# A change to a kernel

A Trainium2 kernel in Tile for eight cores. Each change is traced through the code before it is run; then its result is given, and at the end why.

## The inputs

From the reference program:

~~~python
D_MODEL = 1024
BATCH = 1
SEQ = 256
DEPTH = 2
CHUNK = 64
Q_BLOCK = 128
MEM_LEN = 256
GMLP_BLOCK = 128
A_GROUPS = 4
A_CH = 128
A_WIDTH = A_GROUPS * A_CH
B_HEADS = 4
B_HEAD_DIM = 128
B_WIDTH = B_HEADS * B_HEAD_DIM
C_HEADS = 4
C_QK_DIM = 64
C_V_DIM = 2 * C_QK_DIM
C_WIDTH = C_HEADS * C_V_DIM
D_GROUPS = 8
D_WIDTH = 512
CONV_W = 3
EVEN_IN = 2 * A_WIDTH + 3 * B_WIDTH + B_HEADS
ODD_IN = 2 * (2 * C_HEADS * C_QK_DIM) + C_WIDTH + 3 * D_WIDTH
EVEN_MIX = A_WIDTH + B_WIDTH
ODD_MIX = C_WIDTH + D_WIDTH
M_HEADS = 4
M_HEAD_DIM = D_MODEL // M_HEADS
D_FF = 2816
N_EXPERTS = 8
TOP_K = 2
D_FF_EXPERT = 3584
REL_BUCKETS = 32
REL_MAX_DIST = 128
EPS = 1e-6
N_EVEN = (DEPTH + 1) // 2
N_ODD = DEPTH // 2
kernel_name = 'hybrid_streaming_encoder_gmlp_fox_diffattn_shortconv_moe'
~~~

The reference program's inputs, by name, type and shape, before any split over the cores:

~~~text
x: bfloat16 [1, 256, 1024]
mem: bfloat16 [1, 256, 1024]
norm_mix: bfloat16 [2, 1024]
norm_mem_q: bfloat16 [2, 1024]
norm_mem_kv: bfloat16 [2, 1024]
norm_ffn: bfloat16 [2, 1024]
norm_final: bfloat16 [1024]
even_w_in: bfloat16 [1, 1024, 2564]
fox_b_f: bfloat16 [1, 4]
gmlp_v_gain: bfloat16 [1, 512]
gmlp_w_s: bfloat16 [1, 4, 128, 128]
gmlp_b_s: bfloat16 [1, 4, 128]
even_w_out: bfloat16 [1, 1024, 1024]
odd_w_in: bfloat16 [1, 1024, 3072]
diff_lambda_q1: bfloat16 [1, 64]
diff_lambda_k1: bfloat16 [1, 64]
diff_lambda_q2: bfloat16 [1, 64]
diff_lambda_k2: bfloat16 [1, 64]
diff_subln_gain: bfloat16 [1, 512]
conv_w: bfloat16 [1, 3, 512]
odd_w_out: bfloat16 [1, 1024, 1024]
rel_bias: bfloat16 [32, 4]
mem_w_q: bfloat16 [2, 1024, 1024]
mem_w_kv: bfloat16 [2, 1024, 2048]
mem_w_o: bfloat16 [2, 1024, 1024]
ffn_w_gate: bfloat16 [1, 1024, 2816]
ffn_w_up: bfloat16 [1, 1024, 2816]
ffn_w_down: bfloat16 [1, 2816, 1024]
router_w: bfloat16 [1, 1024, 8]
moe_w_gate: bfloat16 [1, 8, 1024, 3584]
moe_w_up: bfloat16 [1, 8, 1024, 3584]
moe_w_down: bfloat16 [1, 8, 3584, 1024]
~~~

## The kernel

This version passes the check below.

~~~python
import math
import ml_dtypes
import numpy as np
import concourse.bass as bass
from concourse import mybir
F32 = mybir.dt.float32
BF = mybir.dt.bfloat16
ACT = mybir.ActivationFunctionType
ALU = mybir.AluOpType
AX = mybir.AxisListType
EPS = 1e-6
NEG = -1.0e30
NWARM = 14
WINDOW = 4
LAM_INIT = 0.8 - 0.6 * math.exp(-0.3)
LNEXP = "natural_log_exp_and_others"
GELU = "gelu_apprx_tanh_and_others"
SILU = "silu_and_others"
GROUPS = [list(range(8))]
ALL8 = ("core_a", "core_b", "hbm")
QUAD = ("core_b", "hbm")
def input_shard_spec():
    return {
        "fox_b_f": (None, QUAD),
        "gmlp_v_gain": (None, QUAD),
        "gmlp_w_s": (None, QUAD, None, None),
        "gmlp_b_s": (None, QUAD, None),
        "diff_subln_gain": (None, QUAD),
        "conv_w": (None, None, QUAD),
        "rel_bias": (None, QUAD),
        "mem_w_q": (None, None, QUAD),
        "mem_w_o": (None, QUAD, None),
        "ffn_w_gate": (None, None, ALL8),
        "ffn_w_up": (None, None, ALL8),
        "ffn_w_down": (None, ALL8, None),
        "moe_w_gate": (None, ALL8, None, None),
        "moe_w_up": (None, ALL8, None, None),
        "moe_w_down": (None, ALL8, None, None),
    }
def rel_bucket_np(rel):
    n_half, max_exact = 16, 8
    ret = np.where(rel > 0, n_half, 0)
    n = np.abs(rel)
    nf = np.maximum(n, 1).astype(np.float32)
    large = max_exact + (
        np.log(nf / np.float32(max_exact)) / np.float32(math.log(128 / max_exact)) * np.float32(n_half - max_exact)
    ).astype(np.int32)
    large = np.minimum(large, n_half - 1)
    return ret + np.where(n < max_exact, n, large)
def const_tables():
    bf = ml_dtypes.bfloat16
    i = np.arange(128)
    k = np.arange(256)
    ident = np.eye(128)
    u0 = (i[:, None] <= k[None, :]).astype(np.float32)
    u1 = (128 + i[:, None] <= k[None, :]).astype(np.float32)
    iota = np.broadcast_to(1.0 + k[None, :], (128, 256))
    shared = np.concatenate([ident, u0, u1, iota], axis=1).astype(bf)
    masks = []
    for s in range(2):
        q = s * 128 + i
        causal = np.where(k[None, :] <= q[:, None], 0.0, NEG)
        chunk = np.where(k[None, :] // 64 <= q[:, None] // 64, 0.0, NEG)
        masks.append(np.concatenate([causal, chunk], axis=1))
    masks = np.concatenate(masks, axis=0).astype(bf)
    rel = np.minimum(np.arange(512) - 255, 255)
    onehot = (rel_bucket_np(rel)[None, :] == np.arange(32)[:, None]).astype(bf)
    return shared, masks, onehot
def kernel(tc, ins, outs):
    nc = tc.nc
    V, A, PE, GP, SP = nc.vector, nc.scalar, nc.tensor, nc.gpsimd, nc.sync
    pid = nc.partition_id()
    half = pid // 4
    g = pid % 4
    shared_np, masks_np, onehot_np = const_tables()
    shared_d = nc.inline_tensor(shared_np, name="c_shared")
    masks_d = nc.inline_tensor(masks_np, name="c_masks")
    onehot_d = nc.inline_tensor(onehot_np, name="c_onehot")
    scratch = nc.dram_tensor("skew", [128, 512], BF)
    pools = []
    def pool(**kw):
        p = tc.tile_pool(**kw)
        pools.append(p)
        return p.__enter__()
    cp = pool(name="const", bufs=1)
    wp = pool(name="w", bufs=19)
    fp = pool(name="fold", bufs=10)
    ap = pool(name="act", bufs=1)
    tp = pool(name="tmp", bufs=2)
    t1 = pool(name="tmp1", bufs=1)
    pa = pool(name="psa", bufs=4, space=bass.MemoryType.PSUM)
    pb = pool(name="psb", bufs=2, space=bass.MemoryType.PSUM)
    last_act = [None]
    def table(name):
        if last_act[0] is None:
            last_act[0] = A.preload_act_table_set(name)
            return
        with tc.issue_after(last_act[0].ins):
            last_act[0] = A.preload_act_table_set(name)
    def act(*args, **kw):
        if last_act[0] is None:
            last_act[0] = A.activation(*args, **kw)
        else:
            with tc.issue_after(last_act[0].ins):
                last_act[0] = A.activation(*args, **kw)
    def disjoint(*insts):
        for i, b in enumerate(insts):
            for a in insts[:i]:
                tc.declare_no_dep(b.ins, a.ins, reason="disjoint columns")
    def wslot(shape):
        return wp.tile(shape, BF, name="w", tag="w")
    def fslot(shape):
        return fp.tile(shape, BF, name="fw", tag="fw")
    def bank(shape, dt=F32):
        return pa.tile(shape, dt, name="pa", tag="pa")
    def wide(shape, dt=F32):
        return pb.tile(shape, dt, name="pb", tag="pb")
    rs_in = [cp.tile([128, 8, 256], BF, name=f"rs_in{i}")[:] for i in range(2)]
    for t in rs_in:
        V.memset(t, 0.0)
    issued = []
    behind = mybir.DependencyInfo(mybir.DependencyClass.Sync, mybir.DependencyReason.DATA)
    def load(out, in_):
        d = SP.dma_start(out, in_)
        if windowed[0] and len(issued) >= WINDOW:
            tc.add_manual_dep(d.ins, issued[-WINDOW].ins.name, behind, reason="loads in flight")
        if gate[0] is not None:
            tc.add_manual_dep(d.ins, gate[0].ins.name, behind, reason="loads behind an exchange")
            gate[0] = None
        issued.append(d)
    gate = [None]
    windowed = [True]
    x_sb = wslot([128, 2, 1024])
    for b in range(2):
        load(x_sb[:, b, :], ins["x"][0, b * 128 : (b + 1) * 128, :])
    cst = cp.tile([128, 896], BF, name="cst")
    A.dma_start(cst[:], shared_d[:])
    ident, u0, u1, iota = cst[:, 0:128], cst[:, 128:384], cst[:, 384:640], cst[:, 640:896]
    x_own = ap.tile([32, 1024], BF, name="x_own")
    load(x_own[:], ins["x"][0, bass.ds(pid * 32, 32), :])
    stack = ap.tile([32, 128], BF, name="stack")
    A.dma_start(stack[0:16, :], ins["norm_mix"][:, :].rearrange("l (k p) -> (l k) p", p=128))
    A.dma_start(stack[16:32, :], ins["norm_mem_kv"][:, :].rearrange("l (k p) -> (l k) p", p=128))
    stack2 = ap.tile([45, 128], BF, name="stack2")
    GP.dma_start(stack2[0:16, :], ins["norm_mem_q"][:, :].rearrange("l (k p) -> (l k) p", p=128))
    GP.dma_start(stack2[40:41, :], ins["gmlp_v_gain"][:, :])
    GP.dma_start(stack2[16:32, :], ins["norm_ffn"][:, :].rearrange("l (k p) -> (l k) p", p=128))
    GP.dma_start(stack2[32:40, :], ins["norm_final"][:].rearrange("(k p) -> k p", p=128))
    GP.dma_start(stack2[41:42, :], ins["diff_subln_gain"][:, :])
    GP.dma_start(stack2[42:45, :], ins["conv_w"][0])
    msk = cp.tile([128, 512], BF, name="msk")
    load(msk[:], masks_d[bass.ds(half * 128, 128), :])
    def col_slice(w, off):
        return w.rearrange("(k p) n -> p k n", p=128)[:, :, bass.ds(off, 128)]
    ew = ins["even_w_in"][0]
    w0a, w0b, w0c = wslot([128, 8, 2, 128]), wslot([128, 8, 2, 128]), wslot([128, 8, 128])
    load(w0b[:, :, 0, :], col_slice(ew, 512 + g * 128))
    load(w0a[:, :, 0, :], col_slice(ew, g * 128))
    load(w0c[:], col_slice(ew, 1536 + g * 128))
    load(w0a[:, :, 1, :], col_slice(ew, 1024 + g * 128))
    load(w0b[:, :, 1, :], col_slice(ew, 2048 + g * 128))
    wf = cp.tile([128, 8, 4], BF, name="wf")
    A.dma_start(wf[:], ew.rearrange("(k p) n -> p k n", p=128)[:, :, 2560:2564])
    bf_b = cp.tile([128, 1], BF, name="bf_b")
    A.dma_start(bf_b[:], ins["fox_b_f"][:, :].to_broadcast([128, 1]))
    ws_sb = ap.tile([128, 128], BF, name="ws_sb")
    A.dma_start(ws_sb[:], ins["gmlp_w_s"][0, 0])
    bs_b = cp.tile([128, 128], BF, name="bs_b")
    GP.dma_start(bs_b[:], ins["gmlp_b_s"][0].to_broadcast([128, 128]))
    mem_sb = wslot([128, 2, 1024])
    load(mem_sb[:], ins["mem"][0].rearrange("(b p) d -> p b d", p=128))
    def load_rows(src_of):
        t = wslot([128, 2, 1024])
        for j in range(2):
            load(t[:, j, :], src_of(j))
        return t
    def load_out_w(w):
        return load_rows(lambda j: w[bass.ds(j * 512 + g * 128, 128), :])
    def load_xattn(l):
        wq, wk, wv = wslot([128, 8, 256]), wslot([128, 8, 256]), wslot([128, 8, 256])
        kv = ins["mem_w_kv"][l].rearrange("(k p) n -> p k n", p=128)
        for h in range(2):
            load(wk[:, 4 * h : 4 * h + 4, :], kv[:, 4 * h : 4 * h + 4, bass.ds(g * 256, 256)])
        for h in range(2):
            load(wv[:, 4 * h : 4 * h + 4, :], kv[:, 4 * h : 4 * h + 4, bass.ds(1024 + g * 256, 256)])
        q = ins["mem_w_q"][l].rearrange("(k p) n -> p k n", p=128)
        for h in range(2):
            load(wq[:, 4 * h : 4 * h + 4, :], q[:, 4 * h : 4 * h + 4, :])
        wo = load_rows(lambda j: ins["mem_w_o"][l, j * 128 : (j + 1) * 128, :])
        return wq, wk, wv, wo
    wout0 = load_out_w(ins["even_w_out"][0])
    wq0, wk0, wv0, wo0 = load_xattn(0)
    fg = ins["ffn_w_gate"][0].rearrange("(k p) n -> p k n", p=128)
    fu = ins["ffn_w_up"][0].rearrange("(k p) n -> p k n", p=128)
    fm = [(0, 128), (128, 128), (256, 96)]
    wgu = []
    for off, m in fm:
        t = wslot([128, 2, 8, m])
        load(t[:, 0], fg[:, :, off : off + m])
        load(t[:, 1], fu[:, :, off : off + m])
        wgu.append(t)
    fd = ins["ffn_w_down"][0]
    wd_a = load_rows(lambda j: fd[j * 128 : (j + 1) * 128, :])
    wd_b = wslot([96, 1024])
    load(wd_b[:], fd[256:352, :])
    lamt = cp.tile([128, 4, 64], BF, name="lamt")
    for n, nm in enumerate(["diff_lambda_q1", "diff_lambda_k1", "diff_lambda_q2", "diff_lambda_k2"]):
        GP.dma_start(lamt[:, n, :], ins[nm][:, :].to_broadcast([128, 64]))
    oh_sb = ap.tile([32, 512], BF, name="oh_sb")
    GP.dma_start(oh_sb[:], onehot_d[:])
    rel_sb = cp.tile([32, 1], BF, name="rel_sb")
    GP.dma_start(rel_sb[:], ins["rel_bias"][:, :])
    wr = cp.tile([128, 8, 8], BF, name="wr")
    GP.dma_start(wr[:], ins["router_w"][0].rearrange("(k p) n -> p k n", p=128))
    mg = ins["moe_w_gate"][0, 0].rearrange("(k p) n -> p k n", p=128)
    mu = ins["moe_w_up"][0, 0].rearrange("(k p) n -> p k n", p=128)
    md = ins["moe_w_down"][0, 0]
    moe_tiles = {}
    def load_moe(i):
        j, w = i // 3, i % 3
        alloc = fslot if 18 <= i < 26 else wslot
        if w < 2:
            src = (mg, mu)[w]
            t = alloc([128, 8, 256])
            for h in range(2):
                load(t[:, 4 * h : 4 * h + 4, :], src[:, 4 * h : 4 * h + 4, j * 256 : (j + 1) * 256])
        else:
            t = alloc([128, 2, 1024])
            for r in range(2):
                load(t[:, r, :], md[(2 * j + r) * 128 : (2 * j + r + 1) * 128, :])
        moe_tiles[i] = t
    next_moe = [0]
    def load_moe_upto(n):
        while next_moe[0] < n:
            load_moe(next_moe[0])
            next_moe[0] += 1
    eps_t = cp.tile([128, 1], F32, name="eps_t")
    V.memset(eps_t[:], EPS)
    last_act[0] = A.preload_act_table_set(LNEXP)
    ones = cp.tile([128, 128], BF, name="ones")
    V.memset(ones[:], 1.0)
    gT = cp.tile([128, 77], F32, name="gT")
    def load_gains(src, off):
        n = src.shape[0]
        st_ps = bank([128, n], BF)
        PE.transpose(st_ps[:], src[:], ident[0:n, 0:n])
        V.tensor_copy(gT[:, off : off + n], st_ps[:])
    order = tc.manual_schedule(engines={mybir.EngineType.PE})
    order.__enter__()
    load_gains(stack, 0)
    rs_rv = [cp.tile([128, 8, 256], BF, name=f"rs_rv{i}")[:] for i in range(2)]
    ag = [cp.tile([128, 8, 8, 32], BF, name=f"ag_rv{i}")[:] for i in range(2)]
    ag_rv = ag[0]
    xn_lo = cp.tile([128, 8, 32], BF, name="xn_lo")
    ident32 = cp.tile([128, 128], F32, name="ident32")
    V.tensor_copy(ident32[:], ident)
    xT = cp.tile([128, 8, 32], F32, name="xT")
    xn = cp.tile([128, 8, 32], BF, name="xn")
    def gain(i, ntok):
        return gT[:, i * 8 : i * 8 + 8].unsqueeze(2).to_broadcast([128, 8, ntok])
    def rstd_from(ssq, n, name):
        r = tp.tile(list(ssq.shape), F32, name=name + "_r")
        act(r[:], ssq, ACT.Ln, bias=eps_t[0 : ssq.shape[0]], scale=1.0 / n)
        act(r[:], r[:], ACT.Exp, scale=-0.5)
        return r
    def rows_rstd(src, name):
        ssq = tp.tile([128, 2], F32, name=name + "_ssq")
        for b in range(2):
            junk = t1.tile([128, 1024], BF, name="junk", tag="junk")
            A.activation(junk[:], src[:, b, :], ACT.Square, accum_out=ssq[:, b : b + 1])
        return rstd_from(ssq[:], 1024, name)
    def rows_to_free(r, name):
        rb = t1.tile([128, 2, 128], F32, name="rb", tag="rb")
        ps = bank([128, 256])
        for b in range(2):
            V.tensor_scalar(rb[:, b, :], ones[:], r[:, b : b + 1], None, ALU.mult)
            PE.matmul(ps[:, b * 128 : (b + 1) * 128], rb[:, b, :], ident32[:], start=True, stop=True)
        t = ap.tile([128, 256], F32, name=name)
        V.tensor_copy(t[:], ps[:])
        return t
    def transpose_gain(src, dsts, first):
        for b in range(2):
            lo_eng = V if first else GP
            ps = wide([128, 8, 128], BF)
            for k in range(8):
                PE.transpose(ps[:, k, :], src[:, b, k * 128 : (k + 1) * 128], ident)
            bs = slice(b * 128, (b + 1) * 128)
            for hi, lo, gi in dsts:
                for ks in (slice(0, 4), slice(4, 8)):
                    x32 = tp.tile([128, 4, 128], F32, name="x32", tag="x32")
                    V.tensor_tensor(x32[:], ps[:, ks, :], gain(gi, 128)[:, ks, :], ALU.mult)
                    A.copy(hi[:, ks, bs], x32[:])
                    lo_eng.tensor_tensor(lo[:, ks, bs], x32[:], hi[:, ks, bs], ALU.subtract)
    xhl = [fslot([128, 8, 256]), fslot([128, 8, 256])]
    transpose_gain(x_sb, [(xhl[0], xhl[1], 0)], True)
    warm = bank([128, 512])
    for i in range(NWARM):
        PE.matmul(warm[:], ident, cst[:, 128:640], start=True, stop=True)
    xr = rows_rstd(x_sb, "x")
    xrB = rows_to_free(xr, "xrB")
    xo_ps = bank([128, 8, 32], BF)
    for k in range(8):
        PE.transpose(xo_ps[:, k, :], x_own[:, k * 128 : (k + 1) * 128], ident[0:32, 0:32])
    V.tensor_copy(xT[:], xo_ps[:])
    def own_tokens(src, name):
        t = tp.tile([128, 8, 128], BF, name="own", tag="own")
        V.tensor_copy(t[:], src[:, :, bass.ds(half * 128, 128)])
        return t
    def own_from_ag():
        t = tp.tile([128, 8, 128], BF, name="own", tag="own")
        V.tensor_copy(
            t[:].rearrange("p k (r t) -> p r k t", r=4), ag_rv[:, bass.ds(half * 4, 4), :, :]
        )
        return t
    def softmax_rows(lg, scale=None):
        nmx = tp.tile([128, 1], F32, name="nmx")
        V.tensor_reduce(nmx[:], lg, AX.X, ALU.max, negate=True)
        e = tp.tile([128, 256], F32, name="e", tag="e")
        ssum = tp.tile([128, 1], F32, name="ssum")
        if scale is None:
            act(e[:], lg, ACT.Exp, bias=nmx[:], accum_out=ssum[:])
        else:
            V.tensor_tensor(nmx[:], nmx[:], scale[:], ALU.mult)
            act(e[:], lg, ACT.Exp, scale=scale[:], bias=nmx[:], accum_out=ssum[:])
        r = tp.tile([128, 1], F32, name="rsm")
        V.reciprocal(r[:], ssum[:])
        return e, r
    def transpose_p(p):
        ps = bank([128, 2, 128], BF)
        for b in range(2):
            PE.transpose(ps[:, b, :], p[:, b * 128 : (b + 1) * 128], ident)
        pT = tp.tile([128, 2, 128], BF, name="pT", tag="pT")
        V.tensor_copy(pT[:], ps[:])
        return pT
    def emit_partial(pairs, hl=False):
        ps = wide([128, 8, 128])
        for n in range(8):
            for j, (w, y) in enumerate(pairs):
                PE.matmul(ps[:, n, :], w[:, n * 128 : (n + 1) * 128], y, start=(j == 0), stop=(j == len(pairs) - 1))
        own = bass.ds(half * 4, 4)
        da, db = [t[:, own, :].rearrange("p s (n t) -> p n s t", n=8) for t in rs_in]
        src = ps[:].rearrange("p n (s t) -> p n s t", s=4)
        lo, hi = slice(0, 4), slice(4, 8)
        if hl:
            A.copy(da[:, lo], src[:, lo])
            A.copy(da[:, hi], src[:, hi])
            V.tensor_tensor(db[:, lo], src[:, lo], da[:, lo], ALU.subtract)
            V.tensor_tensor(db[:, hi], src[:, hi], da[:, hi], ALU.subtract)
        else:
            a = V.tensor_copy(da[:, lo], src[:, lo])
            b = A.copy(da[:, hi], src[:, hi])
            disjoint(a, b)
    ccm = tc.collective(
        replica_groups=GROUPS, sems=15, shared_outs=[t.rearrange("p r f -> p (r f)") for t in rs_rv] + [t.rearrange("p r k t -> p (r k t)") for t in ag]
    )
    cc = ccm.__enter__()
    sem_i = [0]
    def next_sem():
        s = cc.sems[sem_i[0]]
        sem_i[0] += 1
        return s
    def busy(n):
        ps = bank([128, 512])
        for i in range(n):
            PE.matmul(ps[:], ident, cst[:, 128:640], start=True, stop=True)
    def reduce_scatter(src, quad, hl=False, pieces=0, raw=None, keep_busy=True):
        parts = rs_in if hl else [src]
        waits = []
        for t, rv in zip(parts, rs_rv):
            s = next_sem()
            waits.append((s, cc.remote_dma_broadcast_einops(rv, t, remote_sem=s, rearrange="R p S f -> S p R f"), rv))
        for s, inc, rv in waits:
            cc.wait_inc(s, inc, acquire=[rv])
        fill(pieces)
        if pieces == 0 and keep_busy:
            busy(7)
        ps = bank([128, 256])
        if quad:
            todo = [rv[:, bass.ds(half * 4 + i, 1), :] for rv in rs_rv[: len(parts)] for i in range(4)]
        else:
            todo = [rs_rv[0][:, i, :] for i in range(8)]
        for i, t in enumerate(todo):
            PE.matmul(ps[:], ident, t, start=(i == 0), stop=(i == len(todo) - 1))
        xflat = xT[:].rearrange("p k t -> p (k t)")
        if raw is not None:
            V.tensor_tensor(raw, ps[:], xflat, ALU.add)
        V.tensor_tensor(xflat, ps[:], xflat, ALU.add)
        if hl:
            V.tensor_tensor(xn_lo[:].rearrange("p k t -> p (k t)"), xflat, raw, ALU.subtract)
    def norm_own(gi, out, lo=None):
        sq = t1.tile([128, 8, 32], BF, name="sq", tag="sq")
        A.activation(sq[:], xT[:], ACT.Square)
        ps = bank([128, 32])
        for k in range(8):
            PE.matmul(ps[:], ones[:], sq[:, k, :], start=(k == 0), stop=(k == 7))
        xg = t1.tile([128, 8, 32], F32, name="xg", tag="xg")
        V.tensor_tensor(xg[:], xT[:], gain(gi, 32), ALU.mult)
        r = rstd_from(ps[:], 1024, "n")
        rb = r[:].unsqueeze(1).to_broadcast([128, 8, 32])
        if len(out.shape) == 4:
            V.tensor_tensor(
                out,
                xg[:].rearrange("p (i k) t -> p i k t", i=4),
                r[:].unsqueeze(1).unsqueeze(1).to_broadcast([128, 4, 2, 32]),
                ALU.mult,
            )
        elif lo is None:
            V.tensor_tensor(out, xg[:], rb, ALU.mult)
        else:
            V.tensor_tensor(xg[:], xg[:], rb, ALU.mult)
            V.tensor_copy(out, xg[:])
            V.tensor_tensor(lo, xg[:], out, ALU.subtract)
    def all_gather(dst=None, src=None, pieces=0, keep_busy=True, hl=False):
        jobs = [(dst, src)]
        if src is None:
            jobs = list(zip([t.rearrange("p r k t -> p r (k t)") for t in ag], [t[:].rearrange("p k t -> p (k t)") for t in (xn, xn_lo)]))
            jobs = jobs[: 2 if hl else 1]
        waits = []
        for d, t in jobs:
            s = next_sem()
            waits.append((s, cc.remote_dma_broadcast_einops(d, t, remote_sem=s, repeat="R p f -> S p R f"), d))
        for s, inc, d in waits:
            gate[0] = cc.wait_inc(s, inc, acquire=[d])
        fill(pieces)
        if pieces == 0 and keep_busy:
            busy(8)
    def boundary(src, quad, gi, in_rs=0, in_ag=0):
        reduce_scatter(src, quad, pieces=in_rs)
        norm_own(gi, xn[:])
        all_gather(pieces=in_ag)
    def tok_all(k):
        return ag_rv[:, :, k, :]
    def full_from_ag():
        t = fslot([128, 8, 256])
        for b in range(2):
            (V.tensor_copy, A.copy)[b](
                t[:, :, b * 128 : (b + 1) * 128].rearrange("p k (r t) -> p r k t", r=4),
                ag_rv[:, 4 * b : 4 * b + 4, :, :],
            )
        return t
    def acc_hl(out, pairs):
        n = len(pairs)
        for i, (a, b) in enumerate(pairs):
            PE.matmul(out, a, b, start=(i == 0), stop=(i == n - 1))
    folded = []
    work = [None]
    def fill(n=99):
        for _ in range(n):
            if next(work[0], 0) == 0:
                return
    mrB = []
    late = []
    partial1 = []
    def mem_fold(l):
        if l == 1:
            mT.append([fslot([128, 8, 256]) for i in range(2)])
            transpose_gain(mem_sb, [(mT[1][0], mT[1][1], 3)], False)
        kf = tp.tile([128, 2, 256], F32, name="kf", tag="kf")
        kT = ap.tile([128, 2, 2, 256], BF, name="kT")
        vT = ap.tile([128, 2, 256], BF, name="vT")
        mrB2 = mrB[0][:].unsqueeze(1).to_broadcast([128, 2, 256])
        yield
        wq, wk, wv, wo = late if l else (wq0, wk0, wv0, wo0)
        ps = bank([128, 2, 256])
        for h in range(2):
            if h:
                yield
            acc_hl(ps[:, h, :], [(wk[:, k, h * 128 : (h + 1) * 128], t[:, k, :]) for t in mT[l] for k in range(8)])
        V.tensor_tensor(kf[:], ps[:], mrB2, ALU.mult)
        A.copy(kT[:, 0], kf[:])
        V.tensor_tensor(kT[:, 1], kf[:], kT[:, 0], ALU.subtract)
        ps = bank([128, 2, 256])
        yield
        for h in range(2):
            if h:
                yield
            acc_hl(ps[:, h, :], [(wv[:, k, h * 128 : (h + 1) * 128], mT[l][0][:, k, :]) for k in range(8)])
        V.tensor_tensor(vT[:], ps[:], mrB2, ALU.mult)
        wqT = fslot([128, 2, 8, 128])
        for h in range(2):
            yield
            tps = wide([128, 8, 128], BF)
            for k in range(8):
                PE.transpose(tps[:, k, :], wq[:, k, h * 128 : (h + 1) * 128], ident)
            A.copy(wqT[:, h], tps[:])
        fa = [fslot([128, 8, 256]) for i in range(2)]
        for k2 in range(4):
            yield
            ps = bank([128, 2, 256])
            for k in range(2):
                acc_hl(ps[:, k, :], [(wqT[:, h, 2 * k2 + k, :], kT[:, i, h, :]) for h in range(2) for i in range(2)])
            for k in range(2):
                kk = 2 * k2 + k
                gk = gq[:, l * 8 + kk : l * 8 + kk + 1]
                A.mul(fa[0][:, kk, :], ps[:, k, :], gk)
                V.scalar_tensor_tensor(fa[1][:, kk, :], ps[:, k, :], gk, fa[0][:, kk, :], ALU.mult, ALU.subtract)
        partial1[:] = [fa, None]
        fb = fslot([128, 2, 1024])
        for b in range(2):
            yield
            ps = wide([128, 2, 512])
            for n in range(2):
                acc_hl(
                    ps[:, n, :],
                    [(vT[:, h, b * 128 : (b + 1) * 128], wo[:, h, n * 512 : (n + 1) * 512]) for h in range(2)],
                )
            A.copy(fb[:, b, :].rearrange("p (n f) -> p n f", n=2), ps[:])
        folded.append((fa, fb))
    def cross_attention(fold, xs):
        fa, fb = fold
        terms = [(x[:, k, :], f[:, k, :]) for x, f in zip((xs[0], xs[0], xs[-1]), (fa[0], fa[1], fa[0])) for k in range(8)]
        if len(xs) == 1:
            terms = terms[:16]
        sq = t1.tile([128, 8, 128], BF, name="junk", tag="junk")
        A.activation(sq[:], xs[0][:], ACT.Square)
        lg = bank([128, 256])
        acc_hl(lg[:], terms)
        ss = bank([128, 1])
        acc_hl(ss[:], [(sq[:, k, :], ones[:, 0:1]) for k in range(8)])
        e, r = softmax_rows(lg[:], rstd_from(ss[:], 1024, "q"))
        p = tp.tile([128, 256], BF, name="p", tag="p")
        V.tensor_scalar_mul(p[:], e[:], r[:])
        fill(1 if len(xs) > 1 else 99)
        pT = transpose_p(p)
        if len(xs) == 1:
            fa, fb = folded[1]
        emit_partial([(fb[:, b, :], pT[:, b, :]) for b in range(2)])
    xo0 = [t[:, :, bass.ds(half * 128, 128)] for t in xhl]
    ro = ap.tile([128, 1], F32, name="ro")
    V.tensor_copy(ro[:], xr[:, bass.ds(half, 1)])
    table(GELU)
    uv_ps = bank([128, 2, 128])
    acc_hl(uv_ps[:, 1, :], [(t[:, k, :], w0b[:, k, 0, :]) for t in xo0 for k in range(8)])
    acc_hl(uv_ps[:, 0, :], [(w0a[:, k, 0, :], t[:, k, :]) for t in xo0 for k in range(8)])
    ug = ap.tile([128, 2, 128], F32, name="ug")
    uz = t1.tile([128, 128], F32, name="uz")
    V.tensor_tensor(uz[:], uv_ps[:, 0, :], xrB[:, bass.ds(half * 128, 128)], ALU.mult)
    act(ug[:, 1, :], uv_ps[:, 1, :], ACT.Gelu_apprx_tanh, scale=ro[:])
    act(ug[:, 0, :], uz[:], ACT.Gelu_apprx_tanh)
    table(LNEXP)
    vv_ps = bank([128, 2, 136])
    for b in range(2):
        bs = slice(b * 128, (b + 1) * 128)
        acc_hl(vv_ps[:, b, 0:128], [(t[:, k, bs], w0b[:, k, 1, :]) for t in xhl[:1] for k in range(8)])
        acc_hl(vv_ps[:, b, 128:132], [(t[:, k, bs], wf[:, k, :]) for t in xhl for k in range(8)])
    kq_ps = bank([128, 2, 256])
    acc_hl(kq_ps[:, 0, :], [(w0c[:, k, :], t[:, k, :]) for t in xhl[:1] for k in range(8)])
    acc_hl(kq_ps[:, 1, 0:128], [(w0a[:, k, 1, :], t[:, k, :]) for t in xo0[:1] for k in range(8)])
    z = tp.tile([128, 2, 1], F32, name="z")
    V.tensor_tensor(z[:], vv_ps[:, :, 128:132][:, :, bass.ds(g, 1)], xr[:].unsqueeze(2), ALU.mult)
    V.tensor_scalar(z[:], z[:], bf_b[:], None, ALU.add)
    zn = tp.tile([128, 2, 1], F32, name="zn")
    V.tensor_scalar(zn[:], z[:], -1.0, None, ALU.mult)
    za = tp.tile([128, 2, 1], F32, name="za")
    V.tensor_tensor(za[:], z[:], zn[:], ALU.max)
    ez = tp.tile([128, 2, 1], F32, name="ez")
    act(ez[:], za[:], ACT.Exp, scale=-1.0)
    lz = tp.tile([128, 2, 1], F32, name="lz")
    act(lz[:], ez[:], ACT.Ln, bias=1.0)
    nls = tp.tile([128, 2, 1], F32, name="nls")
    V.tensor_scalar(zn[:], zn[:], 0.0, None, ALU.max)
    V.tensor_tensor(nls[:], zn[:], lz[:], ALU.add)
    nhi = tp.tile([128, 2, 1], BF, name="nhi")
    V.tensor_copy(nhi[:], nls[:])
    nlo = tp.tile([128, 2, 1], F32, name="nlo")
    V.tensor_tensor(nlo[:], nls[:], nhi[:], ALU.subtract)
    lsb = ap.tile([128, 4, 128], BF, name="lsb")
    for b in range(2):
        V.tensor_scalar(lsb[:, 2 * b, :], ones[:], nhi[:, b, :], None, ALU.mult)
        V.tensor_scalar(lsb[:, 2 * b + 1, :], ones[:], nlo[:, b, :], None, ALU.mult)
    vsq = t1.tile([128, 128], F32, name="vsq")
    vss = tp.tile([128, 1], F32, name="vss")
    A.activation(vsq[:], ug[:, 1, :], ACT.Square, accum_out=vss[:])
    vr = rstd_from(vss[:], 128, "v")
    vn = t1.tile([128, 128], BF, name="vn")
    vn_op = V.tensor_scalar_mul(vn[:], ug[:, 1, :], vr[:])
    mT = [[fslot([128, 8, 256]) for i in range(2)]]
    mr = rows_rstd(mem_sb, "m")
    transpose_gain(mem_sb, [(mT[0][0], mT[0][1], 2)], False)
    load_gains(stack2, 32)
    gq = cp.tile([128, 16], F32, name="gq")
    V.tensor_scalar(gq[:], gT[:, 32:48], 1.0 / 16.0, None, ALU.mult)
    wT_ps = bank([128, 128], BF)
    PE.transpose(wT_ps[:], ws_sb[:], ident)
    wT = ap.tile([128, 128], BF, name="wT")
    V.tensor_copy(wT[:], wT_ps[:])
    V.memset(wT[64:128, 0:64], 0.0)
    kT0 = ap.tile([128, 256], BF, name="kT0")
    V.tensor_tensor(kT0[:], kq_ps[:, 0, :], xrB[:], ALU.mult)
    vv0 = ap.tile([128, 2, 128], BF, name="vv0")
    for b in range(2):
        V.tensor_scalar(vv0[:, b, :], vv_ps[:, b, 0:128], xr[:, b : b + 1], None, ALU.mult)
    qT0 = ap.tile([128, 128], BF, name="qT0")
    V.scalar_tensor_tensor(
        qT0[:], kq_ps[:, 1, 0:128], 128.0 ** -0.5, xrB[:, bass.ds(half * 128, 128)], ALU.mult, ALU.mult
    )
    mx_ps = bank([128, 128])
    PE.matmul(mx_ps[:], vn[:], wT[:], start=True, stop=True)
    mixed = t1.tile([128, 128], F32, name="mixed")
    V.scalar_tensor_tensor(mixed[:], mx_ps[:], gT[:, 72:73], bs_b[:], ALU.mult, ALU.add)
    V.tensor_tensor(mixed[:], mixed[:], ug[:, 0, :], ALU.mult)
    yaT = ap.tile([128, 2, 128], BF, name="yaT")
    V.tensor_copy(yaT[:, 0, :], mixed[:])
    V.tensor_tensor(yaT[:, 1, :], mixed[:], yaT[:, 0, :], ALU.subtract)
    lg0 = bank([128, 256])
    PE.matmul(lg0[:], ident, msk[:, 0:256], start=True, stop=False)
    PE.matmul(lg0[:], qT0[:], kT0[:], start=False, stop=False)
    for b, u in ((0, u0), (1, u1)):
        PE.matmul(lg0[:], lsb[:, 2 * b, :], u, start=False, stop=False)
        PE.matmul(lg0[:], lsb[:, 2 * b + 1, :], u, start=False, stop=(b == 1))
    mrB.append(rows_to_free(mr, "mrB"))
    work[0] = mem_fold(0)
    e0, r0 = softmax_rows(lg0[:])
    p0 = tp.tile([128, 256], BF, name="p", tag="p")
    V.tensor_scalar_mul(p0[:], e0[:], r0[:])
    fill(2)
    pT0 = transpose_p(p0)
    yb_ps = bank([128, 128])
    for b in range(2):
        PE.matmul(yb_ps[:], vv0[:, b, :], pT0[:, b, :], start=(b == 0), stop=(b == 1))
    ybT = ap.tile([128, 128], BF, name="ybT")
    A.copy(ybT[:], yb_ps[:])
    fill(1)
    emit_partial(
        [(wout0[:, 0, :], yaT[:, 0, :]), (wout0[:, 0, :], yaT[:, 1, :]), (wout0[:, 1, :], ybT[:])], hl=True
    )
    with tc.issue_after(vn_op.ins):
        relb = cp.tile([32, 128], BF, name="relb")
        V.tensor_scalar(relb[:], ones[0:32, :], rel_sb[:], None, ALU.mult)
        tb_ps = bank([128, 512])
        PE.matmul(tb_ps[:], relb[:], oh_sb[:], start=True, stop=True)
        tb = ap.tile([128, 512], BF, name="tb")
        A.copy(tb[:], tb_ps[:])
        SP.dma_start(scratch[:], tb[:])
        bias = ap.tile([128, 256], BF, name="bias")
        flat = scratch[:].rearrange("p f -> (p f)")[0 : 128 * 511].rearrange("(p f) -> p f", f=511)
        SP.dma_start(bias[:], flat[:, bass.ds(255 - half * 128, 256)])
        lprod = t1.tile([128, 2, 64], F32, name="lprod")
        V.tensor_tensor(lprod[:], lamt[:, 0:4:2, :], lamt[:, 1:4:2, :], ALU.mult)
        lsum = tp.tile([128, 2], F32, name="lsum")
        V.tensor_reduce(lsum[:], lprod[:], AX.X, ALU.add)
        lexp = tp.tile([128, 2], F32, name="lexp")
        act(lexp[:], lsum[:], ACT.Exp)
        lam = cp.tile([128, 1], F32, name="lam")
        V.tensor_tensor(lam[:], lexp[:, 0:1], lexp[:, 1:2], ALU.subtract)
        V.tensor_scalar(lam[:], lam[:], LAM_INIT, None, ALU.add)
        gsub = cp.tile([128, 1], F32, name="gsub")
        V.tensor_scalar(gsub[:], gT[:, 73:74], 1.0 - LAM_INIT, None, ALU.mult)
    reduce_scatter(None, True, hl=True, pieces=6, raw=xn[:].rearrange("p k t -> p (k t)"))
    all_gather(hl=True, pieces=99)
    late.extend(load_xattn(1))
    work[0] = mem_fold(1)
    xs0 = []
    for i in range(2):
        t = tp.tile([128, 8, 128], BF, name="own", tag="own")
        V.tensor_copy(
            t[:].rearrange("p k (r t) -> p r k t", r=4), ag[i][:, bass.ds(half * 4, 4), :, :]
        )
        xs0.append(t)
    cross_attention(folded[0], xs0)
    boundary(rs_in[0], True, 6, 1, 1)
    ow = ins["odd_w_in"][0]
    w1a, w1b, w1c = wslot([128, 8, 4, 64]), wslot([128, 8, 2, 128]), wslot([128, 8, 2, 128])
    owr = ow.rearrange("(k p) n -> p k n", p=128)
    for j in range(4):
        load(w1a[:, :, j, :], owr[:, :, bass.ds(j * 256 + g * 64, 64)])
    load(w1b[:, :, 0, :], col_slice(ow, 1024 + g * 128))
    load(w1b[:, :, 1, :], col_slice(ow, 1536 + g * 128))
    load(w1c[:, :, 0, :], col_slice(ow, 2048 + g * 128))
    load(w1c[:, :, 1, :], col_slice(ow, 2560 + g * 128))
    wout1 = load_out_w(ins["odd_w_out"][0])
    load_moe_upto(2)
    marks = []
    def gated(ps, m, dst):
        sil = tp.tile([128, 256], F32, name="sil", tag="sil")
        act(sil[0:m], ps[0:m, 0, :], ACT.Silu)
        marks.append(V.tensor_tensor(dst, sil[0:m], ps[0:m, 1, :], ALU.mult))
    hT = ap.tile([128, 3, 256], BF, name="hT")
    table(SILU)
    for j, (off, m) in enumerate(fm):
        ps = bank([128, 2, 256])
        for i in range(2):
            for k in range(8):
                PE.matmul(ps[0:m, i, :], wgu[j][:, i, k, :], tok_all(k), start=(k == 0), stop=(k == 7))
        gated(ps, m, hT[0:m, j, :])
    table(LNEXP)
    evacs = []
    rsv = rs_in[1].rearrange("p s (n t) -> p n s t", n=8)
    for q in range(2):
        ps = wide([128, 4, 256])
        for n in range(4):
            ns = slice((4 * q + n) * 128, (4 * q + n + 1) * 128)
            PE.matmul(ps[:, n, :], wd_a[:, 0, ns], hT[:, 0, :], start=True, stop=False)
            PE.matmul(ps[:, n, :], wd_a[:, 1, ns], hT[:, 1, :], start=False, stop=False)
            PE.matmul(ps[:, n, :], wd_b[:, ns], hT[0:96, 2, :], start=False, stop=True)
        for h in range(2):
            evacs.append(
                (V.tensor_copy, A.copy)[h](
                    rsv[:, 4 * q + 2 * h : 4 * q + 2 * h + 2],
                    ps[:, 2 * h : 2 * h + 2, :].rearrange("p n (s t) -> p n s t", s=8),
                )
            )
    disjoint(*evacs)
    boundary(rs_in[1], False, 1, 2, 2)
    load_moe_upto(13)
    k1_ps = bank([128, 256])
    for k in range(8):
        PE.matmul(k1_ps[:], w1a[:, k, 2:4, :], tok_all(k), start=(k == 0), stop=(k == 7))
    kT1 = ap.tile([128, 256], BF, name="kT1")
    A.copy(kT1[:], k1_ps[:])
    xo1 = own_from_ag()
    q1_ps = bank([128, 128])
    for k in range(8):
        PE.matmul(q1_ps[:], w1a[:, k, 0:2, :], xo1[:, k, :], start=(k == 0), stop=(k == 7))
    qT1 = ap.tile([128, 128], BF, name="qT1")
    A.mul(qT1[:], q1_ps[:], 0.125)
    lgs = []
    for i in range(2):
        lg = bank([128, 256])
        PE.matmul(lg[:], ident, msk[:, 256:512], start=True, stop=False)
        PE.matmul(lg[:], ident, bias[:], start=False, stop=False)
        PE.matmul(lg[:], qT1[64 * i : 64 * i + 64, :], kT1[64 * i : 64 * i + 64, :], start=False, stop=True)
        lgs.append(lg)
    v1_ps = bank([128, 2, 128])
    xa1 = full_from_ag()
    for b in range(2):
        for k in range(8):
            PE.matmul(v1_ps[:, b, :], xa1[:, k, b * 128 : (b + 1) * 128], w1b[:, k, 0, :], start=(k == 0), stop=(k == 7))
    v1 = ap.tile([128, 2, 128], BF, name="v1")
    V.tensor_copy(v1[:], v1_ps[:])
    hg_ps = bank([128, 2, 256])
    for i, w in enumerate((w1b[:, :, 1, :], w1c[:, :, 1, :])):
        for k in range(8):
            PE.matmul(hg_ps[:, i, :], w[:, k, :], tok_all(k), start=(k == 0), stop=(k == 7))
    gb_ps = bank([128, 128])
    for k in range(8):
        PE.matmul(gb_ps[:], w1c[:, k, 0, :], xo1[:, k, :], start=(k == 0), stop=(k == 7))
    hs = t1.tile([128, 256], F32, name="hs")
    A.copy(hs[:], hg_ps[:, 0, :])
    yc = ap.tile([128, 258], F32, name="ycv")
    V.memset(yc[:, 0:2], 0.0)
    V.tensor_tensor(yc[:, 2:258], hs[:], hg_ps[:, 1, :], ALU.mult)
    yo = t1.tile([128, 130], F32, name="yo")
    V.tensor_copy(yo[:], yc[:, bass.ds(half * 128, 130)])
    c0 = t1.tile([128, 128], F32, name="c0")
    V.tensor_scalar_mul(c0[:], yo[:, 0:128], gT[:, 74:75])
    V.scalar_tensor_tensor(c0[:], yo[:, 1:129], gT[:, 75:76], c0[:], ALU.mult, ALU.add)
    V.scalar_tensor_tensor(c0[:], yo[:, 2:130], gT[:, 76:77], c0[:], ALU.mult, ALU.add)
    ydT = ap.tile([128, 128], BF, name="ydT")
    V.tensor_tensor(ydT[:], c0[:], gb_ps[:], ALU.mult)
    (e1, r1), (e2, r2) = softmax_rows(lgs[0][:]), softmax_rows(lgs[1][:])
    V.tensor_tensor(r2[:], r2[:], lam[:], ALU.mult)
    t2 = t1.tile([128, 256], F32, name="t2")
    V.tensor_scalar_mul(t2[:], e2[:], r2[:])
    pd = tp.tile([128, 256], BF, name="p", tag="p")
    V.scalar_tensor_tensor(pd[:], e1[:], r1[:], t2[:], ALU.mult, ALU.subtract)
    pTd = transpose_p(pd)
    o_ps = bank([128, 128])
    for b in range(2):
        PE.matmul(o_ps[:], v1[:, b, :], pTd[:, b, :], start=(b == 0), stop=(b == 1))
    osq = t1.tile([128, 128], BF, name="osq")
    A.activation(osq[:], o_ps[:], ACT.Square)
    os_ps = bank([128, 128])
    PE.matmul(os_ps[:], ones[:], osq[:], start=True, stop=True)
    orr = rstd_from(os_ps[:], 128, "o")
    ycT = ap.tile([128, 128], BF, name="ycT")
    V.scalar_tensor_tensor(ycT[:], o_ps[:], gsub[:], orr[:], ALU.mult, ALU.mult)
    emit_partial([(wout1[:, 0, :], ycT[:]), (wout1[:, 1, :], ydT[:])])
    reduce_scatter(rs_in[0], True, pieces=2, raw=xn[:].rearrange("p k t -> p (k t)"))
    all_gather(pieces=2)
    load_moe_upto(18)
    cross_attention(partial1, [own_from_ag()])
    boundary(rs_in[0], True, 7)
    order.__exit__(None, None, None)
    rt_ps = bank([128, 2, 8])
    ha = full_from_ag()
    for b in range(2):
        for k in range(8):
            PE.matmul(rt_ps[:, b, :], ha[:, k, b * 128 : (b + 1) * 128], wr[:, k, :], start=(k == 0), stop=(k == 7))
    htok = fslot([128, 2, 1024])
    load_moe_upto(26)
    for b in range(2):
        tps = wide([128, 1024], BF)
        for k in range(8):
            PE.transpose(tps[:, k * 128 : (k + 1) * 128], ha[:, k, b * 128 : (b + 1) * 128], ident)
        tok_copy = A.copy(htok[:, b, :], tps[:])
    lgt = tp.tile([128, 2, 8], F32, name="lgt")
    V.tensor_copy(lgt[:], rt_ps[:])
    top = tp.tile([128, 2, 8], F32, name="top")
    for b in range(2):
        V.max(top[:, b, :], lgt[:, b, :])
    own = tp.tile([128, 2, 1], F32, name="ownl")
    V.tensor_copy(own[:], lgt[:, :, bass.ds(pid, 1)])
    sel = tp.tile([128, 2, 1], F32, name="sel")
    V.tensor_tensor(sel[:], own[:], top[:, :, 1:2], ALU.is_ge)
    selb = tp.tile([128, 2, 1], BF, name="selb")
    V.tensor_copy(selb[:], sel[:])
    pos_ps = bank([128, 4])
    PE.matmul(pos_ps[:, 0:1], u0[:, 0:128], selb[:, 0, :], start=True, stop=True)
    PE.matmul(pos_ps[:, 1:2], u0[:, 128:256], selb[:, 0, :], start=True, stop=False)
    PE.matmul(pos_ps[:, 1:2], u1[:, 128:256], selb[:, 1, :], start=False, stop=True)
    for b in range(2):
        PE.matmul(pos_ps[:, 2:3], ones[:], selb[:, b, :], start=(b == 0), stop=(b == 1))
    pos = tp.tile([128, 2], F32, name="pos")
    V.tensor_tensor(pos[:], pos_ps[:, 0:2], sel[:].rearrange("p b o -> p (b o)"), ALU.mult)
    cnt_i = cp.tile([128, 1], mybir.dt.int32, name="cnt_i")
    V.tensor_copy(cnt_i[:], pos_ps[:, 2:3])
    dd = tp.tile([128, 2, 2], F32, name="dd")
    V.tensor_tensor(dd[:, :, 0:1], top[:, :, 1:2], top[:, :, 0:1], ALU.subtract)
    V.tensor_tensor(dd[:, :, 1:2], own[:], top[:, :, 0:1], ALU.subtract)
    ex = tp.tile([128, 2, 2], F32, name="ex")
    act(ex[:], dd[:], ACT.Exp)
    with tc.issue_after(tok_copy.ins):
        table(SILU)
    den = tp.tile([128, 2, 1], F32, name="den")
    V.tensor_scalar(den[:], ex[:, :, 0:1], 1.0, None, ALU.add)
    V.reciprocal(den[:], den[:])
    gt = tp.tile([128, 2, 1], F32, name="gt")
    V.tensor_tensor(gt[:], ex[:, :, 1:2], den[:], ALU.mult)
    ghl = tp.tile([128, 2, 2], BF, name="ghl")
    V.tensor_copy(ghl[:, :, 0:1], gt[:])
    V.tensor_tensor(ghl[:, :, 1:2], gt[:], ghl[:, :, 0:1], ALU.subtract)
    def expert_pass(base, get, first):
        S = t1.tile([128, 2, 128], BF, name="S", tag="S")
        for b in range(2):
            V.tensor_scalar(S[:, b, :], iota[:, base : base + 128], pos[:, b : b + 1], None, ALU.is_equal)
        hg = t1.tile([128, 8, 128], BF, name="hg", tag="hg")
        hps = wide([128, 8, 128])
        for k in range(8):
            for b in range(2):
                PE.matmul(hps[:, k, :], htok[:, b, k * 128 : (k + 1) * 128], S[:, b, :], start=(b == 0), stop=(b == 1))
        disjoint(V.tensor_copy(hg[:, 0:4, :], hps[:, 0:4, :]), A.copy(hg[:, 4:8, :], hps[:, 4:8, :]))
        sps = bank([128, 2, 128], BF)
        gps = bank([128, 2])
        for b in range(2):
            PE.transpose(sps[:, b, :], S[:, b, :], ident)
            PE.matmul(gps[:], S[:, b, :], ghl[:, b, :], start=(b == 0), stop=(b == 1))
        ST = t1.tile([128, 2, 128], BF, name="ST", tag="ST")
        V.tensor_copy(ST[:], sps[:])
        gl = t1.tile([128, 1], F32, name="gl", tag="gl")
        V.tensor_copy(gl[:], gps[:, 0:1])
        gc = t1.tile([128, 1], F32, name="gc", tag="gc")
        V.tensor_tensor(gc[:], gps[:, 1:2], gl[:], ALU.add)
        yps = wide([128, 2, 512])
        pend = []
        def down(hm, wd, j):
            for i in range(2):
                for n in range(2):
                    PE.matmul(
                        yps[:, n, :], hm[:, i, :], wd[:, i, n * 512 : (n + 1) * 512], start=(j == 0 and i == 0), stop=(j == 13 and i == 1)
                    )
        for j in range(14):
            ps = bank([128, 2, 2, 128])
            tg, tu, td = get(3 * j), get(3 * j + 1), get(3 * j + 2)
            for i in range(2):
                for w, t in enumerate((tg, tu)):
                    acc_hl(ps[:, w, i, :], [(t[:, k, i * 128 : (i + 1) * 128], hg[:, k, :]) for k in range(8)])
            if pend:
                down(*pend.pop())
            sil = tp.tile([128, 2, 128], F32, name="sil", tag="sil")
            act(sil[:], ps[:, 0], ACT.Silu)
            hm = tp.tile([128, 2, 128], BF, name="hm", tag="hm", bufs=3)
            V.tensor_tensor(hm[:], sil[:], ps[:, 1], ALU.mult)
            pend.append((hm, td, j))
        down(*pend.pop())
        table(LNEXP)
        y = [t1.tile([128, 512], BF, name=f"y{i}", tag=f"y{i}") for i in range(2)]
        V.tensor_scalar(y[0][:], yps[:, 0, :], gc[:], None, ALU.mult)
        A.mul(y[1][:], yps[:, 1, :], gc[:])
        evacs = []
        for q in range(2):
            ops = wide([128, 4, 256])
            for n in range(4):
                PE.matmul(ops[:, n, :], y[q][:, n * 128 : (n + 1) * 128], ST[:], start=True, stop=True)
            for h in range(2):
                src = ops[:, 2 * h : 2 * h + 2, :].rearrange("p n (s t) -> p n s t", s=8)
                dst = rsv[:, 4 * q + 2 * h : 4 * q + 2 * h + 2]
                if not first:
                    V.tensor_tensor(dst, src, dst, ALU.add)
                else:
                    evacs.append((V.tensor_copy, A.copy)[h](dst, src))
        disjoint(*evacs)
    def prefetched(i):
        load_moe_upto(min(42, i + 26))
        return moe_tiles[i]
    expert_pass(0, prefetched, True)
    count = nc.values_load(
        cnt_i[0:1, 0:1], min_val=0, max_val=256, skip_runtime_bounds_check_because="a count of at most 256 tokens"
    )
    with tc.If(count > 128):
        def again(i):
            if i not in redo:
                load_moe(i)
                redo.add(i)
            return moe_tiles[i]
        redo = set()
        last_act[0] = None
        windowed[0] = False
        table(SILU)
        expert_pass(128, again, False)
    last_act[0] = None
    reduce_scatter(rs_in[1], False, keep_busy=False)
    xf = cp.tile([128, 2, 4, 32], BF, name="xf")
    norm_own(8, xf[:].rearrange("p k i t -> p i k t"))
    ft_ps = bank([128, 2, 128], BF)
    for k in range(2):
        PE.transpose(ft_ps[:, k, :], xf[:, k, :, :], ident)
    ft = cp.tile([128, 256], BF, name="ft")
    V.tensor_copy(ft[:].rearrange("p (k d) -> p k d", k=2), ft_ps[:])
    og = ag[1].rearrange("p r k t -> p r (k t)")
    all_gather(og, ft[:], keep_busy=False)
    ccm.__exit__(None, None, None)
    od = outs[0][0].rearrange("(r t) (i f) -> i t r f", t=32, i=4)
    for i in range(4):
        (SP, A)[i % 2].dma_start(od[i], og[32 * i : 32 * i + 32, :, :])
    for p in reversed(pools):
        p.__exit__(None, None, None)
~~~

## The check

Each version is built for the chip and then run in the instruction-level simulator with its race detector on. The run must end, and the outputs must be finite and agree with the reference within bounds. A version can fail by a data race, a semaphore race, a deadlock, NaN or inf, wrong values, a read of memory that it has not written, or a refusal by the build. The simulator fills memory that was never written with NaN and refuses most reads of bytes that still belong to an earlier tile. Tile gives a tile its slot at its first write; tiles of one tag take their slots in the order in which the code first writes them, while other ready work may be reordered; a deadlock over slots is found when the kernel is built.

## Change 1, to the kernel above

~~~diff
--- before.py
+++ after.py
@@ -10,6 +10,7 @@
 AX = mybir.AxisListType
 EPS = 1e-6
 NEG = -1.0e30
+TIERS = (96, 112, 128)
 NWARM = 14
 WINDOW = 4
 LAM_INIT = 0.8 - 0.6 * math.exp(-0.3)
@@ -820,11 +821,14 @@
     ghl = tp.tile([128, 2, 2], BF, name="ghl")
     V.tensor_copy(ghl[:, :, 0:1], gt[:])
     V.tensor_tensor(ghl[:, :, 1:2], gt[:], ghl[:, :, 0:1], ALU.subtract)
-    def expert_pass(base, get, first):
-        S = t1.tile([128, 2, 128], BF, name="S", tag="S")
+    S = t1.tile([128, 2, 128], BF, name="S")
+    hg = t1.tile([128, 8, 128], BF, name="hg")
+    ST = t1.tile([128, 2, 128], BF, name="ST")
+    gl = t1.tile([128, 1], F32, name="gl")
+    gc = t1.tile([128, 1], F32, name="gc")
+    def gather(base):
         for b in range(2):
             V.tensor_scalar(S[:, b, :], iota[:, base : base + 128], pos[:, b : b + 1], None, ALU.is_equal)
-        hg = t1.tile([128, 8, 128], BF, name="hg", tag="hg")
         hps = wide([128, 8, 128])
         for k in range(8):
             for b in range(2):
@@ -835,43 +839,60 @@
         for b in range(2):
             PE.transpose(sps[:, b, :], S[:, b, :], ident)
             PE.matmul(gps[:], S[:, b, :], ghl[:, b, :], start=(b == 0), stop=(b == 1))
-        ST = t1.tile([128, 2, 128], BF, name="ST", tag="ST")
         V.tensor_copy(ST[:], sps[:])
-        gl = t1.tile([128, 1], F32, name="gl", tag="gl")
         V.tensor_copy(gl[:], gps[:, 0:1])
-        gc = t1.tile([128, 1], F32, name="gc", tag="gc")
         V.tensor_tensor(gc[:], gps[:, 1:2], gl[:], ALU.add)
+    NSLOT = 26
+    slots = [moe_tiles[i][:].rearrange("p a b -> p (a b)") for i in range(NSLOT)]
+    def expert_tile(i):
+        return slots[i % NSLOT].rearrange("p (a b) -> p a b", a=2 if i % 3 == 2 else 8)
+    def load_slot(i):
+        j, t = i // 3, expert_tile(i)
+        for h in range(2):
+            if i % 3 < 2:
+                src = (mg, mu)[i % 3]
+                load(t[:, 4 * h : 4 * h + 4, :], src[:, 4 * h : 4 * h + 4, j * 256 : (j + 1) * 256])
+            else:
+                load(t[:, h, :], md[(2 * j + h) * 128 : (2 * j + h + 1) * 128, :])
+    def used(i):
+        if i + NSLOT < 42:
+            load_slot(i + NSLOT)
+    def expert_pass(first, C):
         yps = wide([128, 2, 512])
         pend = []
-        def down(hm, wd, j):
+        def down(hm, j):
+            wd = expert_tile(3 * j + 2)
             for i in range(2):
                 for n in range(2):
                     PE.matmul(
-                        yps[:, n, :], hm[:, i, :], wd[:, i, n * 512 : (n + 1) * 512], start=(j == 0 and i == 0), stop=(j == 13 and i == 1)
+                        yps[0:C, n, :], hm[:, i, :], wd[:, i, n * 512 : (n + 1) * 512], start=(j == 0 and i == 0), stop=(j == 13 and i == 1)
                     )
+            used(3 * j + 2)
         for j in range(14):
             ps = bank([128, 2, 2, 128])
-            tg, tu, td = get(3 * j), get(3 * j + 1), get(3 * j + 2)
+            tg, tu = expert_tile(3 * j), expert_tile(3 * j + 1)
             for i in range(2):
                 for w, t in enumerate((tg, tu)):
-                    acc_hl(ps[:, w, i, :], [(t[:, k, i * 128 : (i + 1) * 128], hg[:, k, :]) for k in range(8)])
+                    acc_hl(ps[:, w, i, 0:C], [(t[:, k, i * 128 : (i + 1) * 128], hg[:, k, 0:C]) for k in range(8)])
             if pend:
                 down(*pend.pop())
+            used(3 * j)
+            used(3 * j + 1)
             sil = tp.tile([128, 2, 128], F32, name="sil", tag="sil")
-            act(sil[:], ps[:, 0], ACT.Silu)
+            act(sil[:, :, 0:C], ps[:, 0, :, 0:C], ACT.Silu)
             hm = tp.tile([128, 2, 128], BF, name="hm", tag="hm", bufs=3)
-            V.tensor_tensor(hm[:], sil[:], ps[:, 1], ALU.mult)
-            pend.append((hm, td, j))
+            V.tensor_tensor(hm[:, :, 0:C], sil[:, :, 0:C], ps[:, 1, :, 0:C], ALU.mult)
+            pend.append((hm[:, :, 0:C], j))
         down(*pend.pop())
         table(LNEXP)
         y = [t1.tile([128, 512], BF, name=f"y{i}", tag=f"y{i}") for i in range(2)]
-        V.tensor_scalar(y[0][:], yps[:, 0, :], gc[:], None, ALU.mult)
-        A.mul(y[1][:], yps[:, 1, :], gc[:])
+        V.tensor_scalar(y[0][0:C], yps[0:C, 0, :], gc[0:C], None, ALU.mult)
+        A.mul(y[1][0:C], yps[0:C, 1, :], gc[0:C])
         evacs = []
         for q in range(2):
             ops = wide([128, 4, 256])
             for n in range(4):
-                PE.matmul(ops[:, n, :], y[q][:, n * 128 : (n + 1) * 128], ST[:], start=True, stop=True)
+                PE.matmul(ops[:, n, :], y[q][0:C, n * 128 : (n + 1) * 128], ST[0:C], start=True, stop=True)
             for h in range(2):
                 src = ops[:, 2 * h : 2 * h + 2, :].rearrange("p n (s t) -> p n s t", s=8)
                 dst = rsv[:, 4 * q + 2 * h : 4 * q + 2 * h + 2]
@@ -880,24 +901,34 @@
                 else:
                     evacs.append((V.tensor_copy, A.copy)[h](dst, src))
         disjoint(*evacs)
-    def prefetched(i):
-        load_moe_upto(min(42, i + 26))
-        return moe_tiles[i]
-    expert_pass(0, prefetched, True)
+    gather(0)
     count = nc.values_load(
         cnt_i[0:1, 0:1], min_val=0, max_val=256, skip_runtime_bounds_check_because="a count of at most 256 tokens"
     )
-    with tc.If(count > 128):
-        def again(i):
-            if i not in redo:
-                load_moe(i)
-                redo.add(i)
-            return moe_tiles[i]
-        redo = set()
+    def first_pass(C):
+        issued.clear()
         last_act[0] = None
-        windowed[0] = False
-        table(SILU)
-        expert_pass(128, again, False)
+        expert_pass(True, C)
+    def by_count(sizes):
+        if len(sizes) > 1:
+            with tc.If(count <= sizes[0]) as c:
+                first_pass(sizes[0])
+            with c.Else():
+                by_count(sizes[1:])
+            return
+        first_pass(128)
+        with tc.If(count > 128):
+            issued.clear()
+            windowed[0] = False
+            last_act[0] = None
+            table(SILU)
+            for i in range(42 - NSLOT):
+                load_slot(i)
+            gather(128)
+            expert_pass(False, 128)
+            windowed[0] = True
+    by_count(TIERS)
+    issued.clear()
     last_act[0] = None
     reduce_scatter(rs_in[1], False, keep_busy=False)
     xf = cp.tile([128, 2, 4, 32], BF, name="xf")
~~~

### Trace

1. Diff, hunk by hunk.
 - `TIERS = (96, 112, 128)`: new constant.
 - `S`, `hg`, `ST`, `gl`, `gc` leave `expert_pass` and become one `t1` tile each. `gather(base)` writes them and uses `hps` (tag pb), `sps` and `gps` (tag pa).
 - `slots`, `expert_tile`, `load_slot`, `used`: the 26 resident weight tiles are kept and refilled in place with index `i % 26`.
 - `expert_pass(first, C)`: `ps`, `sil`, `hm`, `yps`, `y`, `ST` and `gc` are cut to C columns or rows.
 - Tail: `gather(0)`, `values_load`, nested `tc.If`/`Else` over C, and the second pass inside the last `Else`. `issued`, `last_act` and `windowed` are reset.

2. Is each slot legal for both shapes? `load_moe` makes `[128, 8, 256]` or `[128, 2, 1024]`, both 2048 bf16 per partition. Since 26 % 3 = 2, tile i and tile i+26 differ in kind: slot 0 holds gate tile 0, then tile 26, a down tile (26 % 3 = 2). `expert_tile(26)` returns `slots[0]` viewed with a=2, giving `[128, 2, 1024]`; `down` reads `wd[:, i, n * 512 : (n + 1) * 512]`. Slot 1 becomes tile 27, a gate tile viewed with a=8. `load_slot` uses the same view and the source formulas of `load_moe`. Writer and reader agree.

3. Are all 26 tiles written before `slots` is formed? `load_moe_upto(26)` follows `htok = fslot(...)`, filling `moe_tiles[0..25]`. Tiles 18 to 25 take eight fold slots, which with `ha` and `htok` makes ten against `bufs=10`. Tiles 0 to 17 need 18 of the 19 w slots. Nothing afterwards calls `fslot` or `wslot`, so holding all of them to the end starves nobody. The old later `load_moe` calls are gone.

4. First pass by hand.
 - j=0 reads tiles 0 and 1; `pend` is empty; `used(0)`, `used(1)` load 26 and 27 into slots 0 and 1.
 - j=1 reads 3 and 4; `down` of j=0 reads tile 2, then `used(2)` loads 28 into slot 2; then 29 and 30 go into slots 3 and 4.
 - j=5 reads 15 and 16; `down(…,4)` reads tile 14 and loads 40; `used(15)` loads 41 into slot 15; `used(16)` does nothing, 42 being out of range.
 - j=8 reads tiles 24 and 25; its `down` at j=9 reads tile 26 from slot 0, loaded at j=0.
 - j=13 reads 39 and 40 in slots 13 and 14; the final `down` reads 41 in slot 15.
 Every refill is traced after the last read of the old content and before the first read of the new. These are accesses to the same tile, so Tile's access history orders the DMA behind the matmuls and the readers behind the DMA.

5. Second pass: after pass one, slots 0 to 15 hold 26 to 41, and 16 to 25 still hold 16 to 25, because only i < 16 refills. `for i in range(42 - NSLOT): load_slot(i)` restores 0 to 15. `expert_pass(False, 128)` then starts from the original set and refills again. No stale weight is read.

6. Could the load window close a cycle or name an instruction from another block? `load` adds a dependency on `issued[-WINDOW]`. `first_pass` begins with `issued.clear()`, so each branch's first four loads have none, and the fifth waits on the first of that same branch. The rerun clears and sets `windowed[0] = False`, restored to True afterwards. `gate[0]`, set by the last boundary's `all_gather`, is consumed by the first load of `load_moe_upto(26)`, outside the conditional. Every edge points backwards.

7. Does cutting to C drop tokens? `iota` column c is 1+c, and `pos` runs 1..count for selected tokens and is 0 otherwise. With count ≤ 96, columns 96 to 127 of `S` are zero, so `hg[:, k, 96:128]`, the same rows of `ST`, and `gc` are zero. Leaving them out subtracts nothing. Count 97..112 takes 112, and 113 upward takes 128; above 128, `gather(128)` covers 129..256. 256 is exact in bf16.

8. Are any unwritten bytes read when C=96? `ps[:, w, i, 0:C]` is written, and `act` and the multiply read `0:C`. `hm[:, :, 0:C]` is written and `pend` stores just that slice. `yps[0:C]` is written by a matmul with C stationary columns; `y[0][0:C]` and `y[1][0:C]` are written on those rows; the output matmul contracts `y[q][0:C, …]` with `ST[0:C]`, equal partition counts from 0. The output `ops[:, n, :]` is all 128 partitions by 256. All closed on matching extents.

9. PSUM groups. `ps` is 2×2×128 fp32 = 2048 bytes, one bank holding four groups. The Trainium skill's PSUM page says a starting matmul clears the whole bank's bits over its quadrants, not the data; each group's eight matmuls run to the end before the next begins, so finished sums survive. `yps[0:C, n, :]` gives each n its own bank, so the two open groups never share one. At C=112 the fourth quadrant's idle rows are never read.

10. Evacuation pairs marked `disjoint`: `hps[:, 0:4]` and `hps[:, 4:8]` are 2 KiB each, separate banks; `ops[:, 0:2]` and `ops[:, 2:4]` likewise. In the multiply, only `ps[:, 1, :, 0:C]` is a PSUM input; `sil` is SBUF. Partition ranges start at 0. Operands are legal.

11. Slots inside a pass: tag pb has two; `yps` holds one while the first `ops` takes the other, and the second `ops` takes whichever frees after `y` or the evacuations. `hps` is finished by the `hg` copies. `hm` has three and at most two are live. The single tiles `S`, `hg`, `ST`, `gc` are rewritten only by `gather(128)`, traced after the first pass's reads, hence tracked as ordinary write-after-read.

12. Activation tables: `table(SILU)` precedes the conditional; each branch runs Silu and ends with `table(LNEXP)`. The rerun loads SILU anew and ends with LNEXP. On every path `norm_own` then finds Ln and Exp active. Since `last_act[0] = None` drops the edge to the outside load, could that load move behind the branch? A conditional is scheduled as a discrete unit, and the load is traced ahead of it. The exact treatment of an edge-free load at that border is not printed.

13. Conditional form: `c.Else()` directly follows its `If`; `count` is loaded before, from `cnt_i`, written by `V.tensor_copy`. All paths write the whole of `rsv`, which `reduce_scatter` reads afterwards. Nested slot and semaphore bookkeeping inside Tile is unseen, so no fault is rested on it.

14. Weighing: no certain fault was met. The riskiest new access is the in-place refill of a slot while its tile is still live, and it is closed by `used(...)` standing after the reading matmuls on the same tile, with `range(42 - NSLOT)` restoring exactly the overwritten sixteen. The remaining doubt is the builder's handling of nested branches. The forecast is a pass.

Verdict before the run: it passes the check (chance of passing: 77 in 100).

### Result

The version passed the check.

## Why change 1 passed

A near version deadlocked:

~~~text
concourse.bass_interp.DeadlockException: Deadlock detected!
Tile hg_3581 (needed by I-3544, BassTileConditionalBlock from kernel.py::922) is waiting for a slot of tag 'hg' (without tag= or offset=, a tile's tag is its name) of pool 'tmp1' (bufs=1); all of that tag's slots are held by hg_1625.
If the tiles on a line above must be live at the same time, raise bufs= for their tag or give some of them another tag.
Core 0 deadlocked waiting for tile slot hg_3581 (space=SB, bytes=262144, tag=Some("hg_tmp1_117")) in instruction I-3544
~~~

From that version to this one:

~~~diff
--- before.py
+++ after.py
@@ -822,9 +822,12 @@
     V.tensor_copy(ghl[:, :, 0:1], gt[:])
     V.tensor_tensor(ghl[:, :, 1:2], gt[:], ghl[:, :, 0:1], ALU.subtract)
+    S = t1.tile([128, 2, 128], BF, name="S")
+    hg = t1.tile([128, 8, 128], BF, name="hg")
+    ST = t1.tile([128, 2, 128], BF, name="ST")
+    gl = t1.tile([128, 1], F32, name="gl")
+    gc = t1.tile([128, 1], F32, name="gc")
     def gather(base):
-        S = t1.tile([128, 2, 128], BF, name="S", tag="S")
         for b in range(2):
             V.tensor_scalar(S[:, b, :], iota[:, base : base + 128], pos[:, b : b + 1], None, ALU.is_equal)
-        hg = t1.tile([128, 8, 128], BF, name="hg", tag="hg")
         hps = wide([128, 8, 128])
         for k in range(8):
@@ -837,11 +840,7 @@
             PE.transpose(sps[:, b, :], S[:, b, :], ident)
             PE.matmul(gps[:], S[:, b, :], ghl[:, b, :], start=(b == 0), stop=(b == 1))
-        ST = t1.tile([128, 2, 128], BF, name="ST", tag="ST")
         V.tensor_copy(ST[:], sps[:])
-        gl = t1.tile([128, 1], F32, name="gl", tag="gl")
         V.tensor_copy(gl[:], gps[:, 0:1])
-        gc = t1.tile([128, 1], F32, name="gc", tag="gc")
         V.tensor_tensor(gc[:], gps[:, 1:2], gl[:], ALU.add)
-        return hg, ST, gc
     NSLOT = 26
     slots = [moe_tiles[i][:].rearrange("p a b -> p (a b)") for i in range(NSLOT)]
@@ -859,6 +858,5 @@
         if i + NSLOT < 42:
             load_slot(i + NSLOT)
-    def expert_pass(gathered, first, C):
-        hg, ST, gc = gathered
+    def expert_pass(first, C):
         yps = wide([128, 2, 512])
         pend = []
@@ -904,5 +902,5 @@
                     evacs.append((V.tensor_copy, A.copy)[h](dst, src))
         disjoint(*evacs)
-    gathered = gather(0)
+    gather(0)
     count = nc.values_load(
         cnt_i[0:1, 0:1], min_val=0, max_val=256, skip_runtime_bounds_check_because="a count of at most 256 tokens"
@@ -911,5 +909,5 @@
         issued.clear()
         last_act[0] = None
-        expert_pass(gathered, True, C)
+        expert_pass(True, C)
     def by_count(sizes):
         if len(sizes) > 1:
@@ -927,5 +925,6 @@
             for i in range(42 - NSLOT):
                 load_slot(i)
-            expert_pass(gather(128), False, 128)
+            gather(128)
+            expert_pass(False, 128)
             windowed[0] = True
     by_count(TIERS)
~~~

The place that could most easily have broken is the slot of `hg` when `gather(128)` runs inside the conditional. `t1` has `bufs=1`, so tag `hg` has one slot.

In the near version `gather` called `t1.tile(..., tag="hg")` each time. `gathered = gather(0)` filled one tile before the conditional, and `expert_pass(gathered, True, C)` read it inside. `expert_pass(gather(128), False, 128)` then wanted a second tile of the tag in the same conditional. The message says this: `hg_3581`, needed by the `BassTileConditionalBlock` I-3544, waits for a slot held by `hg_1625`. `hg_1625` is the tile from `gather(0)`: `gather` is called only twice, and no other line makes a tile of that tag. By Tile's rules a release depends on all accessors and an `If` is scheduled as one discrete unit. The block therefore waits for a release that the first passes' reads, in the conditional around it, hold back.

Here `hg = t1.tile([128, 8, 128], BF, name="hg")` stands once, before `gather`. `gather(128)` rewrites that tile, needs no new slot of tag `hg`, and the rewrite is an ordinary write after the first pass's reads.

In the original kernel the first `expert_pass` ended before the `If`, so its `hg` could be released by then.

On a chip. No chip run of this version is shown, and a pass in the simulator leaves that open.

The trace in hindsight. Step 11 decided it: "The single tiles `S`, `hg`, `ST`, `gc` are rewritten only by `gather(128)`". It treated this as write-after-read and did not ask what a fresh tile of a one-slot tag would do inside the conditional. Step 14 ranked the weight refill as riskiest, while the near run broke at `hg`.

Recounted and sound: 18 w slots and ten fold slots, tile 41 in slot 15, sixteen restored tiles, 2048 bytes of `ps`.

The pass settles the doubt left in step 13 (nested bookkeeping) for the build; the run went only through the arms that the eight cores' counts took, and those counts are not printed. Step 12's doubt (an activation-table load with no edge at the border) is not settled by what is shown, since nothing printed says that the simulator checks which table is active. Both had rested on unseen behaviour of the builder.

To carry over. When a pass moves into a Tile conditional but reads a tile filled before it, check whether the same conditional first-writes another tile of that tag: with `bufs=1` the new tile waits on a release that the conditional's own reads of the old one hold back, whereas rewriting the one tile needs no slot.
